# A change to a kernel

A Trainium2 kernel in raw Bass. Each change is traced through the code before it is run; then its result is given, and at the end why.

## The inputs

From the reference program:

~~~python
D_MODEL = 1024
BATCH = 1
SEQ = 1024
DEPTH = 1
GRID_W = 64
CTX_LEN = 256
D_MIX = D_MODEL
F_WIDTH = D_MIX // 4
N_FGROUPS = 4
FGROUP_DIM = F_WIDTH // N_FGROUPS
SSD_WIDTH = D_MIX - F_WIDTH
SSD_HEAD_DIM = 64
SSD_HEADS = SSD_WIDTH // SSD_HEAD_DIM
SSD_GROUPS = 4
HEADS_PER_GROUP = SSD_HEADS // SSD_GROUPS
D_STATE = 128
BC_WIDTH = SSD_GROUPS * D_STATE
CONV_DIM = SSD_WIDTH + 2 * BC_WIDTH
D_CONV = 7
CHUNK = 128
XBC_OFF = F_WIDTH + SSD_WIDTH
IN_WIDTH = XBC_OFF + CONV_DIM + 2 * SSD_HEADS
D_FF = -(-8 * D_MODEL // (3 * 256)) * 256
N_MOD = 6
EPS = 1e-6
DEPTH_2 = 2
N_MIXERS = 2
N_ATTN_LAYERS = (DEPTH_2 + 1) // 2
N_POOL_LAYERS = DEPTH_2 // 2
N_HEADS = 16
QK_NOPE_DIM = 64
QK_ROPE_DIM = 32
V_HEAD_DIM = 64
Q_LORA_RANK = 256
KV_LORA_RANK = 128
ROPE_THETA = 10000.0
Q_BLOCK = 128
POOL_WINDOWS = (2, 4, 8, 16)
N_POOL_GROUPS = 4
POOL_GROUP_DIM = D_MODEL // N_POOL_GROUPS
N_EXPERT_GROUPS = 8
EXPERTS_PER_GROUP = 8
TOP_K_IN_GROUP = 2
D_EXPERT = 256
LN_EPS = 1e-5
def setup_inputs(seed=0):
    out = dict(first_inputs(seed))
    for name, value in second_inputs(seed + 1).items():
        if name != "x":
            out[name + "_2"] = value
    return out
def setup_inputs(seed=0):
    import zlib
    import numpy as np
    out = dict(_drawn_inputs(seed))
    spreads = {}
    factors = {'ctx': 3.363,
     'b_ada': 2.746,
     'conv_b': 6.462,
     'd_skip': 7.714,
     'mla_q_norm_2': 8.0,
     'mla_kv_norm_2': 8.0,
     'pool_b_2': 3.255,
     'moe_b_grp_2': 21.82,
     'moe_b_exp_2': 24.087}
    for name, (base, spread) in spreads.items():
        noise = np.random.default_rng([zlib.crc32(name.encode()), seed]).standard_normal(out[name].shape)
        drawn = base * np.exp(spread * noise) if base else spread * noise
        out[name] = __import__('jax').numpy.asarray(drawn.astype(out[name].dtype))
    for name, factor in factors.items():
        out[name] = (out[name] * factor).astype(out[name].dtype)
    return out
~~~

## The kernel

This version passes the check below. Parts that the changes do not touch are left out, as marked.

~~~python
from contextlib import ExitStack
import numpy as np
import concourse.bass as bass
from concourse import mybir
F32 = mybir.dt.float32
F32R = mybir.dt.float32r
I32 = mybir.dt.int32
U32 = mybir.dt.uint32
BF16 = mybir.dt.bfloat16
ALU = mybir.AluOpType
ACT = mybir.ActivationFunctionType
AX = mybir.AxisListType
ds = bass.ds
P = 128
L = 1024
D = 1024
LC = 256
NT = L // P
NTC = LC // P
KD = D // P
# ... lines 21 to 45 left out
NE = 64
# ... lines 47 to 59 left out
C_ID, C_UP, C_LO, C_SUP, C_NEG, C_IOTA, C_TOK, C_CB, C_SB, C_FREQ = 0, 128, 256, 384, 512, 640, 768, 784, 912, 1040
# ... lines 61 to 68 left out
COL_GSSD, COL_QN, COL_KVN, COL_CB, COL_LN = 32, 38, 40, 41, 41 + NCV
# ... lines 70 to 120 left out
def keep_busy(pe, K, bank, count):
    for _ in range(count):
        pe.matmul(K.ps[bank][:, :], K.cst[:, C_ID:C_ID + P], K.cst[:, 0:512], start=True, stop=True)
def modulation(nc, K, A):
    NTT = NT + NTC
    with ExitStack() as ctx:
# ... lines 127 to 137 left out
        mm, ev, tr, ok = K.sem("ada_mm"), K.sem("ada_ev"), K.sem("ada_tr"), K.sem("ada_ok")
        ss, rs, junk = sb("ss", [P, NTT]), sb("rs", [P, NTT]), sb("junk", [P, D])
        x_in = [K.sem(f"ada_x{t}") for t in range(NTT)]
        sq, var, root, inv, scaled_a, scaled_v, turned, out_a, out_v, ab = (
            K.sem("ada_" + n) for n in ("sq", "var", "root", "inv", "scaleda", "scaledv", "turned", "outa", "outv", "ab"))
        ones_ok, copied = K.sem("ada_ones"), K.sem("ada_copied")
# ... lines 144 to 152 left out
        ident = K.cst[:, C_ID:C_ID + P]
# ... lines 154 to 289 left out
    K.wz = flat[:, 0:6 * L].rearrange("p (k n) -> p k n", k=KD)
    K.wu = flat[:, 6 * L:8 * L].rearrange("p (k n) -> p k n", k=KD)
    K.late = [flat[:, 10 * L:12 * L], flat[:, 12 * L:14 * L]]
    K.z_in, K.u_in, K.dt_in, K.g_in = (K.sem("pj_" + n) for n in ("z_in", "u_in", "dt_in", "g_in"))
# ... lines 294 to 300 left out
def projections(nc, K, A):
    w_dram = A["w_in"][0].rearrange("(k p) n -> p k n", p=P)
    XF, XFc, HT, HTc, ZT = K.XF, K.XFc, K.HT, K.HTc, K.ZT
    V = XF[:, 10:14, :].rearrange("p a b -> p (a b)").rearrange("p (t n) -> p t n", n=512)
    HH, HHc, HL, HLc = K.HH, K.HHc, K.HL, K.HLc
    ps = K.ps
# ... lines 307 to 309 left out
    with ExitStack() as ctx:
        def sb(n, s, d=F32):
            return ctx.enter_context(nc.sbuf_tensor("pj_" + n, s, d))
        with nc.sbuf_tensor("pj_zh1", [P, KD, 256], F32R) as under:
            zh1 = under
        wbuf = sb("w", [P, 2, KD, P])
        with nc.sbuf_tensor("pj_zh0", [P, KD, 512], F32R) as under:
            zh = [under, zh1]
        with nc.sbuf_tensor("pj_uh", [P, KD, 256], F32R) as under:
# ... lines 319 to 331 left out
        with nc.sbuf_tensor("pj_dT", [P, 3 * P], F32) as turned:
# ... lines 333 to 340 left out
        mm = [K.sem(f"pj_mm{s}") for s in range(2)]
# ... lines 342 to 354 left out
        ident = K.cst[:, C_ID:C_ID + P]
        GATES = [(K.G1, 0, 1, 0, 6), (K.G1, 1, 1, 1, 7), (K.G2, 0, 2, 2, 6), (K.G2, 1, 2, 3, 7)]
        with nc.Block() as block:
# ... lines 358 to 622 left out
            def _(dve):
# ... lines 624 to 644 left out
                turned = ps[6][:, 0:3 * P].rearrange("p (u j n) -> p j u n", u=3, j=4)
# ... lines 646 to 754 left out
def ssd(nc, K, A):
    XF, XFc, TOK, ps, cst = K.XF, K.XFc, K.TOK, K.ps, K.cst
    Y = XF[:, 0:6, :].rearrange("p a b -> p (a b)").rearrange("p (t n) -> p t n", n=SW)
    K.Y = Y
    ident = cst[:, C_ID:C_ID + P]
# ... lines 760 to 802 left out
        K.v_back, K.z_back = K.sem("sd_vback"), K.sem("sd_zback")
# ... lines 804 to 1005 left out
def mixer_output(nc, K, A):
    Y, ZT, V, HT, X, ps = K.Y, K.ZT, K.V, K.HT, K.X, K.ps
    ident = K.cst[:, C_ID:C_ID + P]
    wo = K.XF[:, 6:14, :]
    NJ = SW // P
    with ExitStack() as ctx:
# ... lines 1012 to 1027 left out
        (wo_in, four, gat, sq, sqd, rt, inv, nrm, tr, eva, evv, f_ev, mm, cpy, sq2, var2, rt2, fin, addd) = (K.sem("mo_" + n) for n in (
            "woin", "four", "gat", "sq", "sqd", "rt", "inv", "nrm", "tr", "eva", "evv", "fev", "mm", "cpy", "sq2", "var2", "rt2", "fin", "addd"))
        K.x_out = [K.sem(f"mo_xout{t}") for t in range(NT)]
        with nc.Block() as block:
# ... lines 1032 to 1093 left out
            def _(act):
# ... lines 1095 to 1125 left out
                for g in range(0, 2 * NJ, 2):
                    act.wait_ge(tr, g + 1)
                    act.activation(HT[:, 2 + g // 2, 0:512], ps[4 + g % 4][:, :], ACT.Identity,
                                   scale=K.cols[:, COL_GSSD + g // 2:COL_GSSD + g // 2 + 1], bias=0.0).then_inc(eva, 1)
# ... lines 1130 to 1220 left out
def gate_up(nc, K, A, xreg, xreg_r):
    ps, X = K.ps, K.X
    ident = K.cst[:, C_ID:C_ID + P]
    UNITS = 2 * NPAIR
    w_dram = [A[name][0].rearrange("(k p) n -> p k n", p=P) for name in ("w_gate", "w_up")]
    with ExitStack() as ctx:
        def sb(n, s, d=F32):
            return ctx.enter_context(nc.sbuf_tensor("gu_" + n, s, d))
        with nc.sbuf_tensor("gu_er", [P, 8, 512], F32R, align_bytes=LINE) as under:
            er = under
        early = ctx.enter_context(nc.sbuf_tensor("gu_e", [P, 8, 512], F32, align_bytes=LINE))
        full11, full21 = early[:, 0:4, :], early[:, 4:8, :]
        with nc.sbuf_tensor("gu_f", [P, 4, 4, 512], F32) as under:
# ... lines 1234 to 1257 left out
        K.gu_silud = silud
# ... lines 1259 to 1278 left out
        with nc.Block() as block:
# ... lines 1280 to 1348 left out
            def _(act):
                act.wait_ge(var, 1)
                act.activation(rs[:, :], ss[:, :], ACT.Sqrt).then_inc(root, 1)
                def evict(g):
                    k, h = tile_group(g)
                    act.wait_ge(tr, g + 1)
                    act.activation(hi[g // 4][:, k % 4, :], turned_bank(g), ACT.Identity, scale=K.A2[:, k:k + 1],
                                   bias=K.B2[:, k:k + 1]).then_inc(b_hi, 1)
# ... lines 1357 to 1405 left out
            def _(dve):
                dve.tensor_scalar(ss[:, :], ss[:, :], 1.0 / D, EPS, ALU.mult, ALU.add).then_inc(var, 1)
                dve.wait_ge(root, 1)
# ... lines 1409 to 1436 left out
                def combine(u, i):
                    m, out = u % 2, (gate, mid)[u % 2]
                    bank = [ps[4 * m + n] for n in range(4)]
                    counted = 5 * (u // 2)
                    if i == 1:
# ... lines 1442 to 1445 left out
                        dve.tensor_tensor(out[:, 0, :], first[:, :], bank[1][:, :], ALU.add).then_inc(post[m], 1)
                    elif i == 3:
                        dve.wait_ge(done, 7 * u + i + 1)
                        dve.wait_ge(post[m], counted + 1)
                        dve.tensor_tensor(first[:, :], first[:, :], bank[3][:, :], ALU.add).then_inc(post[m], 1)
                    elif i == 4:
# ... lines 1452 to 1455 left out
                        dve.tensor_tensor(out[:, 2, :], out[:, 2, :], bank[2][:, :], ALU.add).then_inc(post[m], 1)
                    elif i == 5:
# ... lines 1458 to 1461 left out
                        dve.tensor_tensor(out[:, 3, :], first[:, :], bank[0][:, :], ALU.add).then_inc(post[m], 1)
                    elif i == 6:
                        dve.wait_ge(done, 7 * u + i + 1)
                        dve.tensor_tensor(out[:, 1, :], first[:, :], bank[3][:, :], ALU.subtract).then_inc(post[m], 1)
# ... lines 1466 to 1498 left out
                dve.tensor_tensor(t1, full12, full11, ALU.subtract).then_inc(ts, 1)
                split(0, 2)
                dve.wait_ge(ts, 1)
                dve.tensor_tensor(t2, full22, t1, ALU.subtract).then_inc(ts, 1)
                dve.wait_ge(ts, 2)
# ... lines 1504 to 1507 left out
                dve.tensor_tensor(t3, t2, full11, ALU.subtract).then_inc(ts, 1)
                split(0, 4)
                dve.wait_ge(ts, 3)
                dve.wait_ge(tl, 2)
                dve.tensor_tensor(t4, t2, full21, ALU.subtract).then_inc(ts, 1)
# ... lines 1513 to 1548 left out
    K.dn_raw = [xreg[:, 6 * D + s * D:6 * D + (s + 1) * D].rearrange("p (a n) -> p a n", n=512) for s in (2, 3, 0, 1)]
    K.dn_in = [K.sem(f"dn_r{s}") for s in range(NRAW)]
# ... lines 1551 to 1561 left out
def down(nc, K, A, xreg):
    ps, X = K.ps, K.X
# ... lines 1564 to 1566 left out
    with ExitStack() as ctx:
# ... lines 1568 to 1571 left out
        K.dn_extra = extra = sb("extra", [P, NRAW, 512])
        t1, t2 = sb("t1", [P, NPAIR, 512]), sb("t2", [P, NPAIR, 512])
        xin = sb("xin", [P, NX, D])
        sq, root, eps = sb("sq", [P, 2, NT]), sb("root", [P, NT]), sb("eps", [P, 1])
# ... lines 1576 to 1581 left out
        formed, d_hi, d_lo, done, copied, post, ones, squared, total, rooted, gained, fin, mulled, mid_ok, mid_out = (
            K.sem("dn_" + n) for n in ("formed", "dhi", "dlo", "done", "copied", "post", "ones", "squared", "total", "rooted",
# ... lines 1584 to 1593 left out
        with nc.Block() as block:
            @block.sync
            def _(sp):
# ... lines 1597 to 1607 left out
                for n in range(LAST_PAIR, LAST):
                    load(n)
                    if n % NPAIR == 0 and n // NPAIR in range(1, 1 + NX):
                        t = n // NPAIR - 1
                        sp.dma_start(xin[:, t, :], K.xrow[t * P:(t + 1) * P, :]).then_inc(x_in[t], 16)
                for t in range(NX, NT):
                    sp.wait_ge(fin, t - NX + 1)
                    sp.dma_start(xin[:, t % NX, :], K.xrow[t * P:(t + 1) * P, :]).then_inc(x_in[t % NX], 16)
            @block.tensor
            def _(pe):
                for n, (x, p) in enumerate(STEPS):
                    op = ops[n % NSLOT]
                    pe.wait_ge(d_lo, n + 1)
                    for j in range(4):
                        if p == 0 and x in (P5, P3):
                            pe.wait_ge(copied, (j if x == P5 else 4 + j) + 1)
# ... lines 1624 to 1632 left out
            def _(act):
# ... lines 1634 to 1646 left out
                def copy(x, j):
# ... lines 1648 to 1650 left out
                    last.then_inc(copied, 1)
# ... lines 1652 to 1656 left out
                def square_root(t):
                    if t >= 4:
                        act.wait_ge(total, t - 3)
                    act.activation(root[:, t:t + 1], sq[:, 0, t:t + 1], ACT.Sqrt, scale=1.0 / D, bias=eps[:, 0:1]).then_inc(rooted, 1)
# ... lines 1661 to 1691 left out
            def _(dve):
# ... lines 1693 to 1711 left out
                def combine(x, j):
                    dve.wait_ge(done, NPAIR * (x + 1))
                    if x in (P2, P5):
                        dve.wait_ge(copied, (j if x == P2 else 4 + j) + 1)
# ... lines 1716 to 1721 left out
                def finish(t):
                    dve.wait_ge(rooted, t + 1)
                    dve.reciprocal(root[:, t:t + 1], root[:, t:t + 1])
                    dve.drain()
                    dve.wait_ge(gained, t + 1 if t < 4 else t + 5)
                    dve.wait_ge(x_in[t % NX], 16 * (t // NX + 1))
                    dve.scalar_tensor_tensor(out=X[:, t, :], in0=X[:, t, :], scalar=root[:, t:t + 1], in1=xin[:, t % NX, :],
                                             op0=ALU.mult, op1=ALU.add).then_inc(fin, 1)
# ... lines 1730 to 1751 left out
def first_block(nc, K, A, lasting):
    K.midrow = nc.dram_tensor("midrow", [P, 7, NPAIR, 512], F32).ap()
    with ExitStack() as ctx, ExitStack() as x_ctx, ExitStack() as h_ctx:
        def right(stack, n, s, d=F32, line=32):
            return stack.enter_context(nc.sbuf_tensor(n, s, d, side="right", align_bytes=line))
        K.x_ss = right(ctx, "x_ss", [P, NT])
        K.G1, K.G2 = right(ctx, "G1", [P, D], line=LINE), right(ctx, "G2", [P, D])
# ... lines 1759 to 1761 left out
        K.HH = [h.rearrange("p (k n) -> p k n", k=KD) for h in half]
        K.HHc = high[:, KD * 512:KD * 512 + KD * LC].rearrange("p (k n) -> p k n", k=KD)
        xreg = right(x_ctx, "x1", [P, 10 * D])
        K.XC = xreg[:, :].rearrange("p (t n) -> p t n", n=D)
        K.X = K.XC[:, 0:NT, :]
        K.ZT = xreg[:, 0:NT * SW].rearrange("p (t n) -> p t n", n=SW)
        K.V = xreg[:, NT * SW:NT * SW + NT * 512].rearrange("p (t n) -> p t n", n=512)
        with ExitStack() as under:
            low = right(under, "h1r", [P, 10 * D], F32R)
        K.HL = low[:, 0:KD * L].rearrange("p (k t) -> p k t", t=L)
        K.HLc = low[:, KD * L:KD * L + KD * LC].rearrange("p (k t) -> p k t", t=LC)
        hreg = right(h_ctx, "h1", [P, 10 * D])
        K.HT = hreg[:, 0:KD * L].rearrange("p (k t) -> p k t", t=L)
        K.HTc = hreg[:, KD * L:KD * L + KD * LC].rearrange("p (k t) -> p k t", t=LC)
        K.TOK = hreg[:, :].rearrange("p (t n) -> p t n", n=SW + 512)
        K.hraw = hreg[:, :]
        with ExitStack() as ssd_ctx:
            def sb2(n, s, d=F32):
                return ssd_ctx.enter_context(nc.sbuf_tensor(n, s, d))
            with nc.sbuf_tensor("XFr", [P, NCV, L], F32R, align_bytes=LINE) as under:
                K.XL = under[:, :, :].rearrange("p a b -> p (a b)")
            K.XF = ssd_ctx.enter_context(nc.sbuf_tensor("XF", [P, NCV, L], F32, align_bytes=LINE))
            with nc.sbuf_tensor("XFcr", [P, 10 * LC], F32R) as under:
# ... lines 1785 to 1799 left out
        K.X = lasting.enter_context(nc.sbuf_tensor("x2", [P, NT, D], F32, align_bytes=LINE))[:, :, :]
# ... lines 1801 to 1805 left out
        at, used[0] = used[0], used[0] + n
        return spare[:, at:at + n].rearrange("p (a n) -> p a n", n=shape[1])
    K.wq_hi, K.wq_lo = ([[None, None] for s in range(2)] for n in range(2))
    K.wk_hi, K.wk_lo = [None, None], [None, None]
# ... lines 1810 to 1814 left out
        K.wk_hi[s], K.wk_lo[s] = place(2, 64), place(2, 64)
    K.CKV_hi, K.CKV_lo = place(1, L)[:, 0, :], place(1, L)[:, 0, :]
    K.CQ_hi = place(2, L)
# ... lines 1818 to 1840 left out
        last = pool.tensor_tensor(lo, x[:, :, :], hi.bitcast(F32), ALU.subtract)
    return last
def latents(nc, K, A):
    X, HT, ps, cst = K.X, K.HT, K.ps, K.cst
    ident = cst[:, C_ID:C_ID + P]
# ... lines 1846 to 1848 left out
    with ExitStack() as ctx:
# ... lines 1850 to 1860 left out
        (w_in, p_in, pr, tr0, ev0, mm, ev, sq, var, rt, rc, nm, rope, sins, tr, eva, evv, vmm, ve, one) = (K.sem("la_" + n) for n in (
# ... lines 1862 to 1868 left out
        stored = K.sem("la_stored")
        with nc.Block() as block:
            @block.sync
            def _(sp):
# ... lines 1873 to 1876 left out
                sp.dma_start(K.xrow.rearrange("(t p) n -> p t n", p=P), X).then_inc(stored, 16)
                sp.wait_ge(stored, 16)
            @block.tensor
            def _(pe):
# ... lines 1881 to 1888 left out
                pe.transpose(ps[6][:, 0:NT], posr[:, :], ident[0:NT, 0:NT]).then_inc(pr, 1)
                pe.wait_ge(w_in, 32)
                for t in range(NT):
# ... lines 1892 to 1896 left out
                    last.then_inc(mm, 1)
                pe.wait_ge(rope, 1)
                for n in range(NS):
                    s, c = src[n // 2]
                    if n in (8, 10):
                        pe.wait_ge(nm, (n - 6) // 2)
# ... lines 1903 to 1916 left out
            def _(act):
                for n in range(2 * NT):
                    t, h = n // 2, n % 2
                    act.wait_ge(tr0, n + 1)
                    act.activation(HT[:, 4 * h:4 * h + 4, t * P:(t + 1) * P], ps[n % 4][:, :].rearrange("p (k q) -> p k q", q=P), ACT.Copy).then_inc(ev0, 1)
# ... lines 1922 to 1924 left out
                for t in range(NT):
                    act.wait_ge(mm, t + 1)
# ... lines 1927 to 1932 left out
                act.wait_ge(var, 1)
                act.activation(ss[:, :, :], ss[:, :, :], ACT.Sqrt).then_inc(rt, 1)
                for n in range(0, NS, 2):
# ... lines 1936 to 1939 left out
                    else:
                        act.activation(to[:, 0:512], ps[n % 4][:, :], ACT.Identity, scale=K.cols[:, col:col + 1], bias=0.0).then_inc(eva, 1)
# ... lines 1942 to 1945 left out
            def _(pool):
# ... lines 1947 to 1954 left out
                pool.wait_ge(mm, NT)
                split_query_weights(pool, K, 0)
            @block.vector
            def _(dve):
# ... lines 1959 to 2001 left out
                dve.tensor_scalar(ss[:, 1, :], ss[:, 1, :], 1.0 / KVL, EPS, ALU.mult, ALU.add).then_inc(var, 1)
# ... lines 2003 to 2013 left out
                dve.tensor_tensor(lat[:, :, QL:QL + KVL], lat[:, :, QL:QL + KVL], ss[:, 1, :].unsqueeze(2).to_broadcast([P, NT, KVL]), ALU.mult).then_inc(nm, 1)
                evict(0)
                dve.tensor_tensor(lat[:, :, 0:QL], lat[:, :, 0:QL], ss[:, 0, :].unsqueeze(2).to_broadcast([P, NT, QL]), ALU.mult).then_inc(nm, 1)
# ... lines 2017 to 2039 left out
def attention(nc, K, A):
    ps, cst = K.ps, K.cst
    ident = cst[:, C_ID:C_ID + P]
    OF = K.HT
    TURNS_ = attention_turns()
    at = {turn: n for n, turn in enumerate(TURNS_)}
    with ExitStack() as ctx:
# ... lines 2047 to 2061 left out
        def bank(n):
# ... lines 2063 to 2065 left out
        def turned(m):
            return m + high(m)
        last_of_group = {15: 0, 7: 1}
        with nc.Block() as block:
# ... lines 2070 to 2098 left out
            def _(pe):
# ... lines 2100 to 2109 left out
                def keys(n, p):
# ... lines 2111 to 2113 left out
                    for c in range(2):
                        cols = slice(c * 512, (c + 1) * 512)
                        for x, y, z in ((wk_hi, CKV_hi, 0), (wk_hi, CKV_lo, 1), (wk_lo, CKV_hi, 2)):
                            last = pe.matmul(bank(n)[:, cols], x[p % 2].rearrange("p w n -> p (w n)"), y[:, cols], start=z == 0, stop=z == 2)
                    last.then_inc(item, 1)
                def queries(n, p, w):
                    bank_free(n)
                    for c in range(2):
                        cols = slice(c * 512, (c + 1) * 512)
                        for k in range(2):
                            for x, y, z in ((wq_hi, CQ_hi, 0), (wq_hi, CQ_lo, 1), (wq_lo, CQ_hi, 2)):
                                last = pe.matmul(bank(n)[:, cols], x[p % 2][w][:, k, :], y[:, k, cols], start=k == 0 and z == 0, stop=k == 1 and z == 2)
                    last.then_inc(item, 1)
                def scores(n, p, i):
# ... lines 2128 to 2136 left out
                    q, key, S = QT[p % 2][w][:, t * P:(t + 1) * P], K.KT[p % 2][w], bank(n)
# ... lines 2138 to 2142 left out
                def turn(p, i):
# ... lines 2144 to 2146 left out
                    for b in range(0, t + 1, 4):
# ... lines 2148 to 2151 left out
                        for k in range(b, min(b + 4, t + 1)):
                            last = pe.transpose(ps[4 + b // 4][:, (k - b) * P:(k - b + 1) * P], PR[m % 3][:, k * P:(k + 1) * P], ident)
                        last.then_inc(tT, 1)
                def apply(p, i):
# ... lines 2156 to 2166 left out
                    for j in range(4):
                        last = pe.transpose(ps[7][:, j * P:(j + 1) * P], RB[:, j, :], ident)
                    last.then_inc(rt, 1)
                done, group = [], None
                for n, (kind, p, i) in enumerate(TURNS_):
# ... lines 2172 to 2175 left out
                    else:
                        scores(n, p, i)
                        if group is not None:
# ... lines 2179 to 2189 left out
            def _(act):
                def keys(n, p):
                    act.wait_ge(item, n + 1)
                    act.activation(K.KT[p % 2][0][0:64, :], bank(n)[0:64, :], ACT.Identity, bias=0.0)
                    act.activation(K.KT[p % 2][1][64:P, :], bank(n)[64:P, :], ACT.Identity, bias=0.0).then_inc(k_ev, 1)
# ... lines 2195 to 2198 left out
                def weights(n, p, i):
# ... lines 2200 to 2202 left out
                    if m >= 3:
                        act.wait_ge(tT, turned(m - 2))
                    e = (t + 1) * P
                    act.activation(PR[m % 3][:, 0:e], bank(n)[:, 0:e], ACT.Exp, bias=nmx[:, p % 2, i:i + 1], accum_out=sums[:, p % 2, t, w:w + 1])
                    act.drain()
                    act.sem_inc(ex, 1)
                def copy_turned(p, i):
# ... lines 2210 to 2213 left out
                    act.wait_ge(tT, turned(m + 1))
                    act.wait_ge(pv, 2 * p)
                    act.activation(PT[w][:, 4:t + 1, (t % 4) * P:(t % 4 + 1) * P], ps[5][:, 0:(t - 3) * P].rearrange("p (k q) -> p k q", q=P),
                                   ACT.Identity, bias=0.0).then_inc(ta, 1)
# ... lines 2218 to 2229 left out
            def _(dve):
                dve.tensor_copy(mask[:, 0, :], ident)
                dve.tensor_copy(mask[:, 1, :], cst[:, C_NEG:C_NEG + P]).then_inc(m_ok, 1)
                def queries(n, p, w):
                    dve.wait_ge(item, n + 1)
                    dve.tensor_tensor(QT[p % 2][w][:, :], bank(n), K.CS[w][:, :], ALU.mult).then_inc(q_ev, 1)
                def row_max(n, p, i):
                    g, t, w = PAIR_ITEMS[i]
                    dve.wait_ge(item, n + 1)
                    dve.tensor_reduce(nmx[:, p % 2, i:i + 1], bank(n)[:, 0:(t + 1) * P], AX.X, ALU.max, negate=True).then_inc(mx, 1)
                def copy_turned(p, i):
# ... lines 2241 to 2243 left out
                    dve.wait_ge(tT, turned(m + 1) - (1 if t >= 4 else 0))
# ... lines 2245 to 2258 left out
                for n, (kind, p, i) in enumerate(TURNS_):
                    if kind == "q":
                        queries(n, p, i)
                    elif kind == "s":
# ... lines 2263 to 2265 left out
                        if group is not None:
# ... lines 2267 to 2276 left out
def attention_output(nc, K, A, R):
    OF, X, ps, HT = K.HT, K.X, K.ps, K.VV
    ident = K.cst[:, C_ID:C_ID + P]
    NR = 8 + NE
    with ExitStack() as ctx:
        def sb(n, s, d=F32):
            return ctx.enter_context(nc.sbuf_tensor("ao_" + n, s, d))
        g, b = sb("g", [P, D]), sb("b", [P, D])
        wr = sb("wr", [P, KD, NR])
        OH = [sb(f"oh{i}", [P, KD, P], F32R)[:, :, :] for i in range(2)]
        OL = [K.OL, K.spare_rows]
        WH, WL = K.WO_hi, K.WO_lo
        o_hi, o_lo, w_hi, w_lo = (K.sem("ao_" + n) for n in ("ohi", "olo", "whi", "wlo"))
# ... lines 2290 to 2297 stand in the diff
                for t in range(NT):
                    sp.dma_start(X[:, t, :], K.xrow[t * P:(t + 1) * P, :]).then_inc(x_in[t], 16)
                    if t == 1:
                        sp.dma_start(g[:, :], A["ln_g_2"][0, 0:1, :].to_broadcast([P, D])).then_inc(gb_in, 16)
                        sp.dma_start(b[:, :], A["ln_b_2"][0, 0:1, :].to_broadcast([P, D])).then_inc(gb_in, 16)
                sp.dma_start(wr[:, :, 0:8], A["moe_w_grp_2"][0].rearrange("(k p) n -> p k n", p=P)).then_inc(wr_in, 16)
# ... lines 2304 to 2330 stand in the diff
                                         start=k == 0, stop=k == KD - 1)
                    last.then_inc(lg, 1)
                def products(t, h, k):
                    cols = slice(h * 512, (h + 1) * 512)
                    for o, w, z in ((OH, WH, 0), (OH, WL, 1), (OL, WH, 2)):
                        last = pe.matmul(ps[(2 * t + h) % 4][:, :], o[t % 2][:, k, :], w[:, k, cols],
                                         start=k == 0 and z == 0, stop=k == KD - 1 and z == 2)
                    if k == KD - 1:
                        last.then_inc(mm, 1)
                keep_busy(pe, K, 6, 2)
                for t in range(NT):
# ... lines 2342 to 2348 left out
                    for h in range(2):
                        n = 2 * t + h
                        if n >= 4:
                            pe.wait_ge(done, n - 3)
                        for k in range(KD):
                            if h == 1 and k == 2:
                                turn(t - 1)
                            products(t, h, k)
                        if t == 1 and h == 1:
# ... lines 2358 to 2363 stand in the diff
            def _(act):
                def copy_turned(t):
# ... lines 2366 to 2371 stand in the diff
                act.wait_ge(K.wo_in, 16)
                for k in range(KD):
                    act.activation(WH[:, k, :], K.WO[:, k, :], ACT.Copy).then_inc(w_hi, 1)
                split(1)
# ... lines 2376 to 2392 stand in the diff
                    dve.tensor_tensor(WL[:, k, :], K.WO[:, k, :], WH[:, k, :].bitcast(F32), ALU.subtract).then_inc(w_lo, 1)
                split(1)
                for t in range(NT):
                    dve.wait_ge(x_in[t], 16)
                    for h in range(2):
                        n = 2 * t + h
                        x = X[:, t, h * 512:(h + 1) * 512]
                        dve.wait_ge(mm, n + 1)
# ... lines 2401 to 2430 stand in the diff
            return ctx.enter_context(nc.sbuf_tensor("mla_" + n, s, d))
        with nc.sbuf_tensor("mla_WOh", [P, KD, D], F32R, align_bytes=LINE) as under, nc.sbuf_tensor("mla_OL", [P, KD, P], F32R) as slot:
            K.WO_hi, K.OL = under, slot[:, :, :]
        with nc.sbuf_tensor("mla_CQl", [P, 2, L], F32R, align_bytes=LINE) as under:
            K.CQ_lo = under
        K.CQ = ctx.enter_context(nc.sbuf_tensor("mla_CQ", [P, 2, L], F32, align_bytes=LINE))
        K.CKV = sb("CKV", [P, L])
        K.KT = [[sb(f"KT{s}{w}", [P, L]) for w in range(2)] for s in range(2)]
        K.CS = [sb(f"CS{w}", [P, L]) for w in range(2)]
        K.VV = sb("VV", [P, NT, D])
        K.wo_in = K.sem("mla_wo_in", lasting=True)
        pairs = ExitStack()
        K.wq = [[pairs.enter_context(nc.sbuf_tensor(f"mla_wq{s}{w}", [P, 2, P], F32, side="right")) for w in range(2)] for s in range(2)]
        K.wk = [pairs.enter_context(nc.sbuf_tensor(f"mla_wk{s}", [P, 2, 64], F32, side="right")) for s in range(2)]
        with nc.sbuf_tensor("mla_WOq", [P, KD * D], F32R) as under:
            split_places(K, under)
        with nc.sbuf_tensor("mla_WKV", [P, AH, P], F32) as K.WKV:
            latents(nc, K, A)
        with nc.sbuf_tensor("mla_WOl", [P, KD, D], F32R) as under:
            K.WO_lo = under
        K.WO = sb("WO", [P, KD, D])
# ... lines 2452 to 2458 stand in the diff
    sp.dma_start(K.WE[slot], src).then_inc(sem, 16)
FIRST_KNOWN = GRANULES * TURNS.index(0)
KNOWN = (FIRST_KNOWN, FIRST_KNOWN + 1)
LAST = GRANULES * len(TURNS) - 1
AHEAD = 5
def piece_places():
    held, home, follows = [-1] * len(SEATS), {}, {}
# ... lines 2466 to 2478 left out
    return (K.known_in[KNOWN.index(n)], 64) if n in KNOWN else (K.g_in[n % AHEAD], landed(n))
# ... lines 2480 to 2494 left out
def routing_buffers(nc, K, tag, banks, calls):
    R = Memory()
    R.calls, R.ctx = calls, ExitStack()
    R.place = {t: (bank, t - a) for bank, (a, b) in zip(banks, calls) for t in range(a, b)}
    NR = 8 + NE
    def sb(n, s, d=F32):
        return R.ctx.enter_context(nc.sbuf_tensor(tag + n, s, d, side="right"))
    R.br = sb("br", [P, NR])
    R.LG = sb("LG", [P, NT, NR])
    R.g8, R.e8 = sb("g8", [P, NT, 8]), sb("e8", [P, NT, 8])
    R.gi, R.ei = sb("gi", [P, NT, 8], U32), sb("ei", [P, NT, 8], U32)
    R.gs, R.oh, R.xe, R.es = sb("gs", [P, NT]), sb("oh", [P, NT, 8]), sb("xe", [P, NT, 8]), sb("es", [P, NT, 8])
    R.pick = sb("pick", [P, 4, NE])
    R.ek, R.r_ = sb("ek", [P, 2, NT]), sb("r", [P, 2, NT])
    R.Ak = [sb(f"A{k}", [P, NT, NE]) for k in range(2)]
    R.AS = sb("AS", [P, NT, NE], BF16)
    R.sub, R.a_ok, R.br_in = (K.sem(tag + n, lasting=True) for n in ("sub", "a_ok", "br_in"))
    return R
# ... lines 2513 to 2525 stand in the diff
    dve.drain()
    for t in range(a, b):
        dve.max_index(R.gi[:, t, :], R.g8[:, t, :], R.LG[:, t, 0:8])
    dve.tensor_tensor(R.xe[:, ts, :], R.LG[:, ts, 0:8], R.g8[:, ts, 0:1].to_broadcast([P, n, 8]), ALU.subtract).then_inc(R.sub, 1)
    dve.drain()
    dve.tensor_copy(R.gs[:, ts], R.gi[:, ts, 0])
    dve.drain()
    dve.tensor_tensor(R.oh[:, ts, :], iota(8), R.gs[:, ts].unsqueeze(2).to_broadcast([P, n, 8]), ALU.is_equal)
    dve.drain()
    dve.tensor_tensor(R.pick[:, 0:n, :].rearrange("p t (g j) -> p t g j", g=8), R.LG[:, ts, 8:NR].rearrange("p t (g j) -> p t g j", g=8),
                      R.oh[:, ts, :].unsqueeze(3).to_broadcast([P, n, 8, 8]), ALU.mult)
    dve.drain()
    dve.tensor_reduce(R.es[:, ts, :], R.pick[:, 0:n, :].rearrange("p t (g j) -> p t j g", g=8), AX.X, ALU.add)
    dve.drain()
    for t in range(a, b):
        dve.max(R.e8[:, t, :], R.es[:, t, :])
    dve.drain()
    for t in range(a, b):
        dve.max_index(R.ei[:, t, :], R.e8[:, t, :], R.es[:, t, :])
    dve.tensor_tensor(R.r_[:, 0, ts], R.e8[:, ts, 1], R.e8[:, ts, 0], ALU.subtract).then_inc(R.sub, 1)
    dve.drain()
    dve.tensor_copy(R.ek[:, :, ts], R.ei[:, ts, 0:2].rearrange("p t k -> p k t"))
    dve.drain()
    for k in range(2):
        dve.scalar_tensor_tensor(out=R.ek[:, k, ts], in0=R.gs[:, ts], scalar=8.0, in1=R.ek[:, k, ts], op0=ALU.mult, op1=ALU.add)
    dve.drain()
    for k in range(2):
        dve.tensor_tensor(R.Ak[k][:, ts, :], iota(NE), R.ek[:, k, ts].unsqueeze(2).to_broadcast([P, n, NE]), ALU.is_equal)
    dve.drain()
    dve.tensor_tensor(R.AS[:, ts, :], R.Ak[0][:, ts, :], R.Ak[1][:, ts, :], ALU.add).then_inc(R.a_ok, 1)
def gather_rows(pool, K, q, place, sem):
    pool.indirect_dma_start(place, None, K.xrow, bass.IndirectOffsetOnAxis(ap=K.GIDX[:, q:q + 1], axis=0),
                            bounds_check=L - 1, oob_is_err=False).then_inc(sem, 16)
def routing(nc, K, A, layer, tag, R):
    ps, cst = K.ps, K.cst
    xe, r_, Ak, AS = R.xe, R.r_, R.Ak, R.AS
    F, ovc = K.F, K.ovc
    with ExitStack() as ctx:
# ... lines 2564 to 2571 left out
        one, before, code, numbers = (sb(n, [P, P], BF16) for n in ("one", "before", "code", "numbers"))
# ... lines 2573 to 2580 left out
        with nc.Block() as block:
# ... lines 2582 to 2596 left out
            def _(pe):
# ... lines 2598 to 2614 left out
                pe.matmul(ps[2][:, :].rearrange("p (t e) -> p t e", e=NE), code[:, :],
                          ranked_at[:, :].unsqueeze(1).to_broadcast([P, NT, NE]), start=False, stop=True).then_inc(cmm, 1)
# ... lines 2617 to 2627 left out
            def _(act):
# ... lines 2629 to 2631 left out
                for xg in gather_buffers(K):
                    act.activation(xg.rearrange("p (k n) -> p k n", n=P), cst[:, C_ID:C_ID + P].unsqueeze(1).to_broadcast([P, KD, P]),
                                   ACT.Copy, scale=0.0)
            @block.vector
            def _(dve):
# ... lines 2637 to 2687 left out
                dve.tensor_tensor(BO[:, :, :], iota(MAIN).unsqueeze(1).to_broadcast([P, 2 * NT, MAIN]),
                                  blf[:, :].unsqueeze(2).to_broadcast([P, 2 * NT, MAIN]), ALU.is_equal)
                dve.tensor_tensor(K.GT[:, 1, :], K.GT[:, 0, :], r_[:, 0, :], ALU.mult)
                dve.drain()
                for v in range(2):
                    last = dve.tensor_tensor(BV[:, :, v, :], BO[:, :, :],
                                             cst[:, C_VAL:C_VAL + 4 * NT].rearrange("p (n v) -> p n v", v=2)[:, :, v].unsqueeze(2).to_broadcast([P, 2 * NT, MAIN]), ALU.mult)
# ... lines 2695 to 2711 left out
    ps, cst, F = K.ps, K.cst, K.F
# ... lines 2713 to 2718 left out
        base, at, ge, rwf, blf = (sb(n, [P, 2 * NT]) for n in ("base", "at", "ge", "rwf", "blf"))
# ... lines 2720 to 2796 left out
def ranked_experts(nc, K, A, layer, tag, ctx, E):
    ps, cst = K.ps, K.cst
    ident = cst[:, C_ID:C_ID + P]
    hr, place = K.hreg, K.place
    NW, NG, NY = len(TURNS), 4, 3
# ... lines 2802 to 2804 left out
    turned = [sum((n + 1) // 2 for n in passes[:x]) for x in range(NW)]
# ... lines 2806 to 2823 left out
    E.turned, E.multiplied, E.before_last, E.scattered = tx, ym, end[NW - 2], [(sc[i], 16 * len(range(i, MAIN, NY))) for i in range(NY)]
# ... lines 2825 to 2868 left out
    def tensor(pe):
        def turn_x(x):
            for q in range(start[x], end[x]):
                pe.wait_ge(ga[q % NG], 16 * (q // NG + 1))
                for h, copied in enumerate((txa, txv)):
                    if q >= 1:
                        pe.wait_ge(copied, q)
# ... lines 2876 to 2913 left out
        def last_second_product():
# ... lines 2915 to 2917 left out
            for kk in range(2):
                pe.wait_ge(K.last_in[kk], 64)
                for q in range(start[x], end[x]):
                    i = q - start[x]
                    if kk == 0:
                        pe.wait_ge(thv, turned[x] + i // 2 + 1)
# ... lines 2924 to 2932 left out
        def second_product(x):
            n = x * GRANULES + 2
            pe.wait_ge(*arrival(K, n))
            for q in range(start[x], end[x]):
                i = q - start[x]
                pe.wait_ge(thv, turned[x] + i // 2 + 1)
# ... lines 2939 to 2981 left out
    def vector(dve):
# ... lines 2983 to 2992 left out
        def copy_h(x):
            for m in range((passes[x] + 1) // 2):
                n = min(2, passes[x] - 2 * m) * DE
                dve.wait_ge(th, turned[x] + m + 1)
# ... lines 2997 to 3014 left out
def experts(nc, K, A, layer, tag, first, count, w_in, w_base):
    ps, cst = K.ps, K.cst
    ident = cst[:, C_ID:C_ID + P]
# ... lines 3018 to 3033 left out
        def wait(eng, sem, b, n, least=0):
# ... lines 3035 to 3199 left out
def moe(nc, K, A, layer, R, after):
    with ExitStack() as ctx:
# ... lines 3202 to 3205 left out
        K.place = ring_places(K)
        K.g_in, K.known_in = [K.sem(f"moe{layer}_g{s}") for s in range(AHEAD)], K.known[layer]
        K.last_in = [K.sem(f"moe{layer}_last{k}") for k in range(2)]
        chosen = ExitStack()
        K.F = chosen.enter_context(nc.sbuf_tensor(f"moe{layer}_F", [P, 5, 2 * NT], F32))
        K.ovc = chosen.enter_context(nc.sbuf_tensor(f"moe{layer}_ovc", [NE, 1], F32))
# ... lines 3212 to 3214 left out
        K.WE = [w.rearrange("p (g n) -> p g n", n=PIECE) for w in raw]
        K.W13 = [w[:, 0:KD * 2 * DE].rearrange("p (k j n) -> p k j n", k=KD, j=2) for w in raw]
        K.W2 = [w[:, KD * 2 * DE:].rearrange("p (k n) -> p k n", k=2) for w in raw]
# ... lines 3218 to 3222 left out
        with ExitStack() as under:
            for i in range(AT_TOP):
                K.place.append(under.enter_context(nc.sbuf_tensor(f"moe{layer}_top{i}", [P, PIECE], F32, side="right"))[:, :])
# ... lines 3226 to 3251 left out
def between_experts(nc, K, A, R, ctx, E):
    ps = K.ps
    ident = K.cst[:, C_ID:C_ID + P]
    NR = 8 + NE
    X, hr, NX, NN = K.X, K.hreg, 7, 3
# ... lines 3257 to 3269 left out
    wr = early[:, 6 * D + 4 * (2 * P + 16):6 * D + 4 * (2 * P + 16) + KD * NR].rearrange("p (k n) -> p k n", k=KD)
# ... lines 3271 to 3275 left out
    (mix_in, band_in, row_in, gb_in, wr_in, ready, ones, gated, summed, root1, scale1, norm1, scaled, pooled, pm_ok, mixed,
     added, root2, scale2, norm2, out, turned, copied, lg, stored) = (K.sem("be_" + n) for n in (
        "mix_in", "band_in", "row_in", "gb_in", "wr_in", "ready", "ones", "gated", "summed", "root1", "scale1", "norm1", "scaled",
        "pooled", "pm_ok", "mixed", "added", "root2", "scale2", "norm2", "out", "turned", "copied", "lg", "stored"))
    def sync(sp):
        src = K.yrow.rearrange("(t p c) n -> t p c n", p=P, c=2)
        def load_x(t):
            sp.dma_start(X[:, t, :], K.xrow[t * P:(t + 1) * P, :]).then_inc(x_in[t], 16)
# ... lines 3284 to 3300 left out
        for t in range(1, NT):
# ... lines 3302 to 3305 left out
            if t == 2:
                sp.dma_start(g2, A["ln_g_2"][1, 0:1, :].to_broadcast([P, D])).then_inc(gb_in, 16)
                sp.dma_start(b2, A["ln_b_2"][1, 0:1, :].to_broadcast([P, D])).then_inc(gb_in, 16)
                sp.dma_start(wr[:, :, 0:8], A["moe_w_grp_2"][1].rearrange("(k p) n -> p k n", p=P)).then_inc(wr_in, 16)
                sp.dma_start(wr[:, :, 8:NR], A["moe_w_exp_2"][1].rearrange("(k p) n -> p k n", p=P)).then_inc(wr_in, 16)
                routing_bias(sp, A, R, 1)
        for t in range(NT):
            sp.wait_ge(out, t + 1)
            sp.dma_start(K.xrow[t * P:(t + 1) * P, :], X[:, t, :]).then_inc(stored, 16)
# ... lines 3315 to 3321 left out
        sp.wait_ge(R.br_in, 32)
        sp.wait_ge(stored, 16 * NT)
    def gpsimd(pool):
        pool.memset(eps[:, :], LN_EPS).then_inc(ones, 1)
    def vector(dve):
# ... lines 3327 to 3373 left out
        def gain_and_bias(t):
            dve.wait_ge(norm2, t + 1)
            if t == 0:
                dve.wait_ge(gb_in, 32)
# ... lines 3378 to 3396 left out
        dve.wait_ge(R.br_in, 32)
        for first, last in R.calls:
            dve.wait_ge(lg, last)
            choose_experts(dve, K, R, first, last)
    def scalar(act):
        def gate(t):
            act.wait_ge(y_in[t % NX], 16 * (t // NX + 1))
            act.activation(y[t % NX][:, 0, :], y[t % NX][:, 0, :], ACT.Identity, scale=K.GT[:, 0, t:t + 1], bias=0.0).then_inc(gated, 1)
# ... lines 3405 to 3457 left out
    def tensor(pe):
# ... lines 3459 to 3493 left out
        def logits(t):
# ... lines 3495 to 3497 left out
            bank, at = R.place[t]
# ... lines 3499 to 3513 left out
def final_norm(nc, K, A, ctx, E):
    X, ps = K.X, K.ps
# ... lines 3516 to 3525 left out
    ident = K.cst[:, C_ID:C_ID + P]
# ... lines 3527 to 3530 left out
    gb_in, ones, gated, summed, root, scale, normed, out, stored, formed, added, taken, grown = (K.sem("fn_" + n) for n in (
        "gb_in", "ones", "gated", "summed", "root", "scale", "normed", "out", "stored", "formed", "added", "taken", "grown"))
    def bank(t):
# ... lines 3534 to 3653 left out
        act.activation(factor_on, ident, ACT.Copy, scale=ALPHA).then_inc(formed, 1)
# ... lines 3655 to 3682 left out
def second_block(nc, K, A, lasting):
    K.yrow = nc.dram_tensor("yrow", [2 * L, D], F32).ap()
    K.clear()
    with nc.sbuf_tensor("hregr", [P, 9 * D], F32R, align_bytes=LINE) as under:
        K.spare_rows = under[:, 8 * D:].rearrange("p (k q) -> p k q", q=P)
    K.hreg = lasting.enter_context(nc.sbuf_tensor("hreg", [P, 9 * D], F32, align_bytes=LINE))[:, :]
    K.HT = K.hreg[:, 0:KD * L].rearrange("p (k t) -> p k t", t=L)
    with ExitStack() as ctx:
        def sb(n, s, d=F32):
            return ctx.enter_context(nc.sbuf_tensor(n, s, d))
        K.GT = sb("GT", [P, 2, NT])
        K.EO, K.ORD = sb("EO", [1, OVER + 1], I32), sb("ORD", [1, NE], I32)
        K.SIDX, K.GIDX = sb("SIDX", [P, NB], I32), sb("GIDX", [P, NB], I32)
        with nc.sbuf_tensor("moe_ring", [P, IN_RING, PIECE], F32, align_bytes=LINE) as under:
            K.weights = under
        K.place = ring_places(K)
        K.known = [[K.sem(f"moe{layer}_known{g}", lasting=True) for g in range(len(KNOWN))] for layer in range(2)]
# ... lines 3700 to 3712 left out
    def sem(name, lasting=False):
        s = nc.alloc_semaphore(name=name)
        if not lasting:
            held.append(s)
        return s
# ... lines 3718 to 3722 left out
def build(nc, A):
    with ExitStack() as ctx:
# ... lines 3725 to 3733 left out
        K.xrow = nc.dram_tensor("xrow", [L, D], F32).ap()
# ... lines 3735 to 3764 left out
~~~

## The check

Each version is built for the chip and then run in the instruction-level simulator with its race detector on. The run must end, and the outputs must be finite and agree with the reference within bounds. A version can fail by a data race, a semaphore race, a deadlock, NaN or inf, wrong values, a read of memory that it has not written, or a refusal by the build. The simulator fills memory that was never written with NaN and refuses most reads of bytes that still belong to an earlier tile. The race detector takes semaphore waits and drains, with what follows from them, as order. Queue order serves between TensorE's matmuls and transposes, except in the row-tile case below; on another engine it does not order a compute instruction's write after an earlier compute instruction's read, whatever the distance. It also counts as data races, when nothing orders them, two engines on one PSUM bank and 32-partition quadrant, reads included; two matmuls from different row tiles of one tiling mode into one bank and quadrant; and two Pool instructions in which different Q7 cores both read or both write the same 16 partitions, the cores being counted from each operand's start partition. A wait on an engine's compute instruction covers its earlier compute instructions. Most reads of SBUF or PSUM bytes last written under another tensor's name are refused, padding included.

## Change 1, to the kernel above

~~~diff
--- before.py
+++ after.py
@@ -2290,8 +2290,8 @@
         stats, mv = sb("stats", [P, NT, 2, 6]), sb("mv", [P, NT, 2])
         sd, nm = sb("sd", [P, NT]), sb("nm", [P, NT])
         x_in = [K.sem(f"ao_x{t}") for t in range(NT)]
-        (mm, done, gb_in, wr_in, var, root, rstd, normed, bd, turned, copied, lg, stored) = (K.sem("ao_" + n) for n in (
-            "mm", "done", "gb_in", "wr_in", "var", "root", "rstd", "normed", "bd", "turned", "copied", "lg", "stored"))
+        (mm, done, gb_in, wr_in, var, root, centred, bd, turned, copied, lg, stored, b_turned, b_copied, b_mm, b_added) = (K.sem("ao_" + n) for n in (
+            "mm", "done", "gb_in", "wr_in", "var", "root", "centred", "bd", "turned", "copied", "lg", "stored", "bturned", "bcopied", "bmm", "badded"))
         with nc.Block() as block:
             @block.sync
             def _(sp):
@@ -2304,27 +2304,42 @@
                 sp.dma_start(wr[:, :, 8:NR], A["moe_w_exp_2"][0].rearrange("(k p) n -> p k n", p=P)).then_inc(wr_in, 16)
                 routing_bias(sp, A, R, 0)
                 for t in range(NT):
-                    sp.wait_ge(bd, t + 1)
-                    sp.dma_start(K.xrow[t * P:(t + 1) * P, :], X[:, t, :]).then_inc(stored, 16)
                     if t == NT - 2:
                         sp.wait_ge(mm, 2 * NT)
                         load_known(sp, K, A, 0, 0, 3)
+                    sp.wait_ge(bd, t + 1)
+                    sp.dma_start(K.xrow[t * P:(t + 1) * P, :], X[:, t, :]).then_inc(stored, 16)
                 load_known(sp, K, A, 0, 3, 7)
                 sp.wait_ge(stored, 16 * NT)
             @block.tensor
             def _(pe):
                 def turn(t):
-                    pe.wait_ge(bd, t + 1)
+                    pe.wait_ge(centred, t + 1)
                     if t >= 1:
                         pe.wait_ge(copied, 2 * t)
+                        pe.wait_ge(b_copied, 2)
                     for h in range(2):
                         for k in range(4):
                             last = pe.transpose(ps[4 + h][:, k * P:(k + 1) * P], X[:, t, (4 * h + k) * P:(4 * h + k + 1) * P], ident)
                         last.then_inc(turned, 1)
+                def turn_bias():
+                    pe.wait_ge(gb_in, 32)
+                    pe.wait_ge(copied, 2)
+                    for h in range(2):
+                        for k in range(4):
+                            last = pe.transpose(ps[4 + h][:, k * P:(k + 1) * P], b[:, (4 * h + k) * P:(4 * h + k + 1) * P], ident)
+                        last.then_inc(b_turned, 1)
+                def bias_logits():
+                    pe.wait_ge(b_copied, 2)
+                    for k in range(KD):
+                        last = pe.matmul(ps[7][:, 0:NR], HT[:, k, (NT - 1) * P:], wr[:, k, :], start=k == 0, stop=k == KD - 1)
+                    last.then_inc(b_mm, 1)
                 def logits(t):
                     pe.wait_ge(copied, 2 * t + 2)
-                    if t == NT - 1:
-                        pe.wait_ge(done, 2 * t - 1)
+                    if t == NT - 2:
+                        pe.wait_ge(done, 2 * t + 1)
+                    if t == 4:
+                        pe.wait_ge(b_added, 1)
                     bank, at = R.place[t]
                     for k in range(KD):
                         last = pe.matmul(ps[bank][:, at * NR:(at + 1) * NR], HT[:, k, t * P:(t + 1) * P], wr[:, k, :],
@@ -2358,6 +2373,12 @@
                             pe.wait_ge(wr_in, 32)
                         if h == 1:
                             logits(t - 1)
+                        if t == 1 and h == 1:
+                            turn_bias()
+                        if t == 2 and h == 1:
+                            bias_logits()
+                pe.wait_ge(done, 2 * NT - 2)
+                keep_busy(pe, K, 1, 1)
                 turn(NT - 1)
                 logits(NT - 1)
             @block.scalar
@@ -2366,6 +2387,10 @@
                     for h in range(2):
                         act.wait_ge(turned, 2 * t + h + 1)
                         act.activation(HT[:, 4 * h:4 * h + 4, t * P:(t + 1) * P], ps[4 + h][:, :].rearrange("p (k q) -> p k q", q=P), ACT.Copy).then_inc(copied, 1)
+                def copy_bias():
+                    for h in range(2):
+                        act.wait_ge(b_turned, h + 1)
+                        act.activation(HT[:, 4 * h:4 * h + 4, (NT - 1) * P:], ps[4 + h][:, :].rearrange("p (k q) -> p k q", q=P), ACT.Copy).then_inc(b_copied, 1)
                 def split(t):
                     act.activation(OH[t % 2], OF[:, :, t * P:(t + 1) * P], ACT.Copy).then_inc(o_hi, 1)
                 split(0)
@@ -2376,17 +2401,21 @@
                 for t in range(NT):
                     act.wait_ge(var, t + 1)
                     act.activation(sd[:, t:t + 1], mv[:, t, 1:2], ACT.Sqrt).then_inc(root, 1)
-                    act.wait_ge(rstd, t + 1)
-                    act.activation(X[:, t, :], X[:, t, :], ACT.Identity, scale=sd[:, t:t + 1], bias=nm[:, t:t + 1]).then_inc(normed, 1)
                     if t + 2 < NT:
                         act.wait_ge(mm, 2 * t + 2)
                         split(t + 2)
                     copy_turned(t)
+                    if t == 0:
+                        copy_bias()
             @block.vector
             def _(dve):
                 def split(t):
                     dve.wait_ge(o_hi, t + 1)
                     dve.tensor_tensor(OL[t % 2], OF[:, :, t * P:(t + 1) * P], OH[t % 2].bitcast(F32), ALU.subtract).then_inc(o_lo, 1)
+                def finish(t):
+                    dve.wait_ge(turned, 2 * t + 2)
+                    dve.scalar_tensor_tensor(out=X[:, t, :], in0=X[:, t, :], scalar=sd[:, t:t + 1], in1=b[:, :],
+                                             op0=ALU.mult, op1=ALU.add).then_inc(bd, 1)
                 split(0)
                 for k in range(KD):
                     dve.wait_ge(w_hi, k + 1)
@@ -2401,30 +2430,35 @@
                         dve.scalar_tensor_tensor(out=x, in0=x, scalar=ALPHA, in1=ps[n % 4][:, :], op0=ALU.mult, op1=ALU.add).then_inc(done, 1)
                         dve.drain()
                         dve.bn_stats(stats[:, t, h, :], x)
+                        if h == 0 and 1 <= t < NT - 1:
+                            finish(t - 1)
                     dve.drain()
                     dve.bn_aggr(mv[:, t, :], stats[:, t, :, :].rearrange("p h c -> p (h c)"))
                     dve.drain()
                     dve.tensor_single_scalar(mv[:, t, 1:2], mv[:, t, 1:2], LN_EPS, ALU.add).then_inc(var, 1)
+                    dve.tensor_single_scalar(nm[:, t:t + 1], mv[:, t, 0:1], -1.0, ALU.mult)
+                    dve.drain()
+                    if t == 0:
+                        dve.wait_ge(gb_in, 32)
+                    dve.scalar_tensor_tensor(out=X[:, t, :], in0=X[:, t, :], scalar=nm[:, t:t + 1], in1=g[:, :], op0=ALU.add, op1=ALU.mult).then_inc(centred, 1)
                     dve.wait_ge(root, t + 1)
                     dve.reciprocal(sd[:, t:t + 1], sd[:, t:t + 1])
-                    dve.drain()
-                    dve.scalar_tensor_tensor(out=nm[:, t:t + 1], in0=mv[:, t, 0:1], scalar=-1.0, in1=sd[:, t:t + 1], op0=ALU.mult, op1=ALU.mult).then_inc(rstd, 1)
-                    dve.wait_ge(normed, t + 1)
-                    if t == 0:
-                        dve.wait_ge(gb_in, 32)
-                    dve.tensor_tensor(X[:, t, :], X[:, t, :], g[:, :], ALU.mult)
-                    dve.drain()
-                    dve.tensor_tensor(X[:, t, :], X[:, t, :], b[:, :], ALU.add).then_inc(bd, 1)
                     if t + 2 < NT:
                         split(t + 2)
+                    if t == 3:
+                        dve.wait_ge(R.br_in, 32)
+                        dve.wait_ge(b_mm, 1)
+                        dve.tensor_tensor(R.br[:, :], ps[7][:, 0:NR], R.br[:, :], ALU.add).then_inc(b_added, 1)
                     if t == NT - 3:
-                        dve.wait_ge(R.br_in, 32)
                         dve.wait_ge(lg, 4)
-                        choose_experts(dve, K, R, 0, 4)
-                dve.wait_ge(lg, NT - 1)
-                choose_experts(dve, K, R, 4, NT - 1)
+                        choose_experts(dve, K, R, 0, 4, sd)
+                    if t == NT - 2:
+                        dve.wait_ge(lg, 6)
+                        choose_experts(dve, K, R, 4, 6, sd)
+                finish(NT - 2)
+                finish(NT - 1)
                 dve.wait_ge(lg, NT)
-                choose_experts(dve, K, R, NT - 1, NT)
+                choose_experts(dve, K, R, 6, NT, sd)
 def mla(nc, K, A):
     with ExitStack() as ctx:
         def sb(n, s, d=F32):
@@ -2452,7 +2486,7 @@
         attention(nc, K, A)
         pairs.close()
         K.clear()
-        K.routing = R = routing_buffers(nc, K, "ro0_", (6, 7, 0), ((0, 4), (4, NT - 1), (NT - 1, NT)))
+        K.routing = R = routing_buffers(nc, K, "ro0_", (6, 7, 0), ((0, 4), (4, NT - 2), (NT - 2, NT)))
         attention_output(nc, K, A, R)
 def expert_weights(sp, K, A, layer, e, slot, sem):
     src = A["moe_w"][layer][ds(e, 1)].rearrange("e g p n -> p (e g) n")
@@ -2513,13 +2547,18 @@
 def routing_bias(sp, A, R, layer):
     sp.dma_start(R.br[:, 0:8], A["moe_b_grp_2"][layer:layer + 1, :].to_broadcast([P, 8])).then_inc(R.br_in, 16)
     sp.dma_start(R.br[:, 8:8 + NE], A["moe_b_exp_2"][layer:layer + 1, :].to_broadcast([P, NE])).then_inc(R.br_in, 16)
-def choose_experts(dve, K, R, a, b):
+def choose_experts(dve, K, R, a, b, scale=None):
     cst, NR, n, ts = K.cst, 8 + NE, b - a, slice(a, b)
     def iota(w):
         return cst[:, C_IOTA:C_IOTA + w].unsqueeze(1).to_broadcast([P, n, w])
     bank, at = R.place[a]
-    dve.tensor_tensor(R.LG[:, ts, :], K.ps[bank][:, at * NR:(at + n) * NR].rearrange("p (t n) -> p t n", n=NR),
-                      R.br[:, :].unsqueeze(1).to_broadcast([P, n, NR]), ALU.add)
+    if scale is None:
+        dve.tensor_tensor(R.LG[:, ts, :], K.ps[bank][:, at * NR:(at + n) * NR].rearrange("p (t n) -> p t n", n=NR),
+                          R.br[:, :].unsqueeze(1).to_broadcast([P, n, NR]), ALU.add)
+    else:
+        for t in range(a, b):
+            dve.scalar_tensor_tensor(out=R.LG[:, t, :], in0=K.ps[bank][:, (at + t - a) * NR:(at + t - a + 1) * NR], scalar=scale[:, t:t + 1],
+                                     in1=R.br[:, :], op0=ALU.mult, op1=ALU.add)
     dve.drain()
     for t in range(a, b):
         dve.max(R.g8[:, t, :], R.LG[:, t, 0:8])
~~~

### Trace

1. The diff, hunk by hunk.
 - Semaphores: `rstd`, `normed` go; `centred`, `b_turned`, `b_copied`, `b_mm`, `b_added` come.
 - Sync: at t=6 the `mm` wait and `load_known(…, 0, 3)` precede the `bd` wait.
 - PE: `turn` waits on `centred` and `b_copied`. `turn_bias` uses banks 4 and 5, `bias_logits` bank 7. `logits` has new waits at t=6 and t=4.
 - PE tail: a wait on `done` and `keep_busy` on bank 1.
 - ACT: the normalising activation goes; `copy_bias` writes HT columns 896:1024.
 - DVE: `finish`, the centring with `nm` and `g`, the bias added into `R.br`, and `choose_experts` over (0,4), (4,6), (6,8) with `sd`.
 - Routing calls: (0,4), (4,6), (6,8) on banks 6, 7, 0. `choose_experts` gains `scale`.

2. Algebra. X becomes (x − mean)·g, then `finish` gives X·rstd + b. Logits on centred X are scaled by rstd and added to `R.br`, which has become bW + br. Every row of `b` is the same, so its transpose times `wr` yields bW on all partitions. These match the former values up to rounding.

3. Do banks 4 and 5 collide? `turn(0)` runs at PE t=1, h=1, k=2. `turn_bias` follows `logits(0)` and waits `copied` ≥ 2. ACT copies the bias after `copy_turned(0)`. `turn(1)` waits `copied` ≥ 2 and `b_copied` ≥ 2. In the middle, `turn(4)` waits `copied` ≥ 8. At the end `turn(7)` waits `copied` ≥ 14. Each overwrite follows ACT's read.

4. HT columns 896:1024. `bias_logits` waits `b_copied` ≥ 2, and `wr_in` was awaited at t=1. ACT overwrites the columns in `copy_turned(7)` after `turned` 15 and 16, which are later PE instructions. The Trainium skill's TensorE page says matmuls complete in program order, so the bias reads are over.

5. Bank 7. DVE reads it at t=3 after `b_mm` ≥ 1. PE's next write there is `logits(4)` at PE t=5, after `b_added` ≥ 1. `logits(5)` uses columns 72:144. DVE reads after `lg` ≥ 6, and `logits(6)` goes to bank 0. Closed by `pe.wait_ge(b_added, 1)`.

6. Banks 0 and 1. The last product in bank 0 is n=12; `logits(6)` waits `done` ≥ 13, which is its eviction. The last in bank 1 is n=13; `keep_busy` waits `done` ≥ 14. The final selection reads bank 0 only after `lg` ≥ 8. No conflict.

7. Is there a cycle through `finish`? At DVE t=1, h=0, `finish(0)` waits `turned` ≥ 2. PE reaches `turn(0)` after products needing only `mm`-independent inputs, `centred` ≥ 1 and nothing later from DVE. At t=6, `finish(5)` waits `turned` ≥ 12. PE before that needs `done` ≥ 10, `centred` ≥ 6, `copied` ≥ 10, all from earlier iterations. `choose_experts(4,6)` waits `lg` ≥ 6, given at PE t=6 by `copied` ≥ 12, whose ACT iteration 5 needs only `var` 6 and `mm` 12. Tail: `turn(7)` needs `centred` ≥ 8 and `done` ≥ 14, both signalled before `finish(6)`. It ends.

8. X ordering. `finish(t)` overwrites X[t] after PE's reads through `turned` 2t+2. The centring write is covered because `turn(t)` waited on it. bn_stats reads are followed by a drain. Stores wait on `bd`. Closed.

9. Sync. The first load still waits `mm` ≥ 16, covering the product operands. Its destinations are in left-out lines, as are those of pieces 3 to 6, which now go out while `sd` still has a reader; nothing printed shows an overlap.

10. DVE statistics: `nm` reads `mv` after a drain, and centring reads `nm` after another. `dve.reciprocal(sd[:, t:t + 1], sd[:, t:t + 1])` reads ACT's value after `root`. The old drain after this reciprocal is removed. Who orders it before `finish(t)`? For t=0 to 5, the next iteration at h=0 executes `dve.drain()` before `finish(t)`. For t=6, iteration 7's drains precede `finish(6)`. The selections (0,4) and (4,6) likewise read only columns with later drains.

11. Last trip, t=7. After the reciprocal of `sd[:, 7:8]`, the conditions `t + 2 < NT`, t==3, t==5 and t==6 are all false. Next come `finish(6)` and `finish(7)`, the latter with `scalar=sd[:, t:t + 1]`. No drain stands between. Does `dve.wait_ge(turned, 16)` cover it? That increment follows `centred` ≥ 8, but `centred` sits on the instruction before the reciprocal. The reciprocal has no increment, and no PE or ACT instruction in that chain waits on anything issued after it; `finish(6)`'s `bd` is awaited only by sync. So the wait does not cover the write.

12. The same column is read again in `choose_experts(…, 6, NT, sd)`, whose first instructions use `scale[:, t:t + 1]`. Its wait, `lg` ≥ 8, descends from the same `turned` and `copied` chain and does not cover the reciprocal either; its first drain comes after these reads.

13. Does queue order help? The Trainium skill's VectorE page says DRAIN does not make a same-engine read-after-write safe, with a stale per-partition scalar measured. It also says one intervening DVE op removed the effect, and `finish(6)` intervenes, so the value may well be right. The check, however, counts waits and drains as order and grants queue order to TensorE only. The pair is unordered on every schedule, though a distance allowance in the detector would excuse it.

14. Operands: the selection reads one PSUM tensor, an SBUF scalar and SBUF `R.br`, which is legal. `R.br` is read only after `R.br_in` ≥ 32 and later drains.

15. Weighing: banks, counts, algebra and liveness close. The open place is the undrained `sd[:, 7:8]` from reciprocal to `finish(7)` and the last selection. The forecast is a data race there, with doubt left by the intervening operation.

Verdict before the run: it fails with a data race (chance of passing: 39 in 100).

### Result

The version failed with a data race.

~~~text
RaceCondition: Single-core race (core 0)
READ(ao_sd) without proper synchronization with prior op WRITE(ao_sd) which is DVE instruction #1744, but this READ is only synchronized with DVE instructions through #1743.
Prior Instruction I-16037 : DVE Reciprocal wait:S[ao_root]>=8 out=[dt.float32@ao_sd_set+7:[[8, 128], [1, 1]]] in=[dt.float32@ao_sd_set+7:[[8, 128], [1, 1]]] 
Current Instruction I-16041 : DVE TensorScalarPtr wait:S[ao_turned]>=16 out=[dt.float32@x2_set+7168:[[8192, 128], [1, 1024]]] in=[dt.float32@x2_set+7168:[[8192, 128], [1, 1024]], dt.float32@ao_sd_set+7:[[8, 128], [1, 1]], dt.float32@ao_b_set:[[1024, 128], [1, 1024]]] op0=AluOpType.mult reverse0=False op1=AluOpType.add reverse1=False apply_transpose=False is_tensor_scalar_addr=False is_scalar_tensor_tensor=True is_tensor_tensor_scan=False negate_second_output=False  update:S[ao_bd]++1
~~~

## Trying a fix

Step 11 found it: writer #1744 is the reciprocal of `sd[:, 7:8]` after `ao_root` 8, and I-16041 is `finish(7)`, whose `ao_turned` 16 covers DVE only through #1743, the centring. One drain ahead of `finish(NT - 1)` orders it and the selection of step 12.

~~~diff
--- before.py
+++ after.py
@@ -2457,4 +2457,5 @@
                         choose_experts(dve, K, R, 4, 6, sd)
                 finish(NT - 2)
+                dve.drain()
                 finish(NT - 1)
                 dve.wait_ge(lg, NT)
~~~

The drain follows the reciprocal and precedes both later readers of column 7, `finish(7)` and the last selection. Columns 0 to 6 already meet a drain in the following trip. No count, bank or allocation changes, and a drain waits only for earlier DVE work, so no cycle arises. The doubt is a fault that the first report hid, above all the destinations of the earlier `load_known`, which stand in left-out lines. Chance of passing: 88 in 100.

The patched version passed the check.

The run confirms that the one drain ends the report and that no further fault shows, though the patched version was not run on a chip. It cures the fault with real order, for `finish(7)` and for the last selection. Where it stands, the drain also waits for `finish(6)`, which this fault does not need. A drain before `finish(NT - 2)`, or right after the reciprocal, would also separate write and read; neither was run.

## Why change 1 failed

The rule comes from the check: on the Vector engine only waits and drains order a write before a later read. Before change 1, the `dve.drain()` after the reciprocal protected the column.

Harm on a chip is unclear. The Trainium skill's VectorE page measures stale per-partition scalars between consecutive operations, but says one intervening DVE operation removes the effect, and the 1024-column `finish(6)` intervenes.

The trace in hindsight. Step 11 decided it, and steps 12 and 13 hold as well. The result settles the doubt in step 13: the detector gives no allowance for the intervening `finish(6)`. The second unordered reader, in step 12, was never reported by itself; the same drain in the patched version precedes it. Step 7 is wrong that ACT iteration 5 needs only `var` 6 and `mm` 12: `copy_turned(5)` also waits for `turned` 11 and 12. Both come from `turn(5)`, which PE issues before `logits(5)`, so there is still no cycle. Step 9 rested on left-out destinations of `load_known`; the patched version's run raised no fault there.

To carry over. When a change removes a drain after a Vector write, trace each later reader, and the last trip separately, where no next iteration supplies a drain. Where no drain stands between, check that the reader's wait descends from a Vector compute instruction at or after the write, not from the one just before it.
